# A change to a kernel

A Trainium2 kernel in raw Bass. Each change is traced through the code before it is run; then its result is given, and at the end why.

## The inputs

From the reference program:

~~~python
D_MODEL = 1024
BATCH = 1
SEQ = 512
DEPTH = 1
DEC_BATCH = 8
DEC_SEQ = 4
PAST_LEN = 4096
PAGE_SIZE = 128
RET_HEADS = 4
RET_QK_DIM = D_MODEL // 8
RET_V_DIM = D_MODEL // 4
RET_CHUNK = 128
RET_THETA = 10000.0
RET_QK = RET_HEADS * RET_QK_DIM
RET_V = RET_HEADS * RET_V_DIM
ATT_GROUPS = ((128, 1), (512, 4), (2048, 16))
N_GROUPS = 3
ATT_HEADS = 4
ATT_HEAD_DIM = 64
ROPE_DIM = ATT_HEAD_DIM // 4
ROPE_THETA = 500000.0
BAND_BLOCK = 128
ATT_W = N_GROUPS * ATT_HEADS * ATT_HEAD_DIM
ATT_OUT = ATT_HEADS * ATT_HEAD_DIM
D_FF = 2816
CONV_W = 3
EPS = 1e-6
IN_WIDTHS = (RET_QK, RET_QK, RET_V, RET_V, ATT_W, ATT_W, ATT_W, D_MODEL, D_MODEL)
D_IN = 2 * RET_QK + 2 * RET_V + 3 * ATT_W + 2 * D_MODEL
kernel_name = 'hybrid_retention_dilated_attn_convffn_step'
F32 = jnp.float32
_drawn_inputs = setup_inputs
def setup_inputs(seed: int = 0) -> dict:
    key = jax.random.key(seed)
    ks = jax.random.split(key, 24)
    nrm = jax.random.normal
    L = DEPTH
    def gain(k):
        return 1.0 + 0.02 * nrm(k, (L, D_MODEL), F32)
    def win_len(w):
        return min(w, PAST_LEN)
    return {
        'x_prompt': nrm(ks[0], (BATCH, SEQ, D_MODEL), F32),
        'x_sample': nrm(ks[1], (DEC_BATCH, DEC_SEQ, D_MODEL), F32),
        'cache_kv_g0': nrm(ks[2], (L, DEC_BATCH, win_len(ATT_GROUPS[0][0]), 2, ATT_HEADS, ATT_HEAD_DIM), F32),
        'cache_kv_g1': nrm(ks[3], (L, DEC_BATCH, win_len(ATT_GROUPS[1][0]), 2, ATT_HEADS, ATT_HEAD_DIM), F32),
        'cache_kv_g2': nrm(ks[4], (L, DEC_BATCH, win_len(ATT_GROUPS[2][0]), 2, ATT_HEADS, ATT_HEAD_DIM), F32),
        'state_ret': 0.5 * nrm(ks[5], (L, DEC_BATCH, RET_HEADS, RET_QK_DIM, RET_V_DIM), F32),
        'state_conv': nrm(ks[6], (L, DEC_BATCH, CONV_W - 1, 2 * D_FF), F32),
        'norm_mix_pre': gain(ks[7]),
        'w_in': nrm(ks[8], (L, D_MODEL, D_IN), F32) * D_MODEL ** -0.5,
        'w_branch_ret': nrm(ks[9], (L, RET_V, D_MODEL), F32) * RET_V ** -0.5,
        'w_branch_attn': nrm(ks[10], (L, ATT_OUT, D_MODEL), F32) * ATT_OUT ** -0.5,
        'w_out': nrm(ks[11], (L, D_MODEL, D_MODEL), F32) * D_MODEL ** -0.5,
        'norm_mix_post': gain(ks[12]),
        'norm_ffn_pre': gain(ks[13]),
        'w_ffn_up': nrm(ks[14], (L, D_MODEL, 2 * D_FF), F32) * D_MODEL ** -0.5,
        'conv_w': nrm(ks[15], (L, CONV_W, 2 * D_FF), F32) * CONV_W ** -0.5,
        'conv_b': 0.02 * nrm(ks[16], (L, 2 * D_FF), F32),
        'w_ffn_down': nrm(ks[17], (L, D_FF, D_MODEL), F32) * D_FF ** -0.5,
        'norm_ffn_post': gain(ks[18]),
    }
def setup_inputs(seed=0):
    import zlib
    import numpy as np
    out = dict(_drawn_inputs(seed))
    spreads = {}
    factors = {'norm_mix_post': 3.51, 'norm_ffn_pre': 2.754, 'conv_b': 3.427, 'norm_ffn_post': 5.004}
    for name, (base, spread) in spreads.items():
        noise = np.random.default_rng([zlib.crc32(name.encode()), seed]).standard_normal(out[name].shape)
        drawn = base * np.exp(spread * noise) if base else spread * noise
        out[name] = __import__('jax').numpy.asarray(drawn.astype(out[name].dtype))
    for name, factor in factors.items():
        out[name] = (out[name] * factor).astype(out[name].dtype)
    return out
~~~

## The kernel

This version passes the check below. Parts that the changes do not touch are left out, as marked.

~~~python
import itertools
import math
from contextlib import ExitStack
import numpy as np
import concourse.bass as bass
from concourse import mybir
D = 1024
KT = D // 128
SEQ = 512
NB = 8
DT = 4
TS = NB * DT
NTOK = SEQ + TS
HALF = NTOK // 2
TILES = 5
PAST = 4096
RH, DK, DV, CHUNK = 4, 128, 256, 128
# ... lines 18 to 20 left out
FT = DFF // 128
# ... lines 22 to 24 left out
S_RET, S_ATT, S_RG, S_GB, S_GA = 0, 16, 34, 42, 58
BA_SLOTS = (S_GA + 7, S_GA + 9)
GA_SLOTS = (*range(S_GA, S_GA + 7), S_GA + 8)
S_OUT = S_GA + 10
S_UP = S_OUT + 8
S_DN = S_UP + 2 * FT
NSLOT = S_DN + FT
BA_W = 256
BLOCKS = ([(S_RET + 4 * n, 4, 2, 512) for n in range(4)] + [(S_ATT + 4 * n, 4, 2, 512) for n in range(4)]
          + [(S_ATT + 16, 2, 4, 256)]
# ... lines 35 to 43 stand in the diff
    return 128 if i < 4 else TS
def cols(i):
    return slice(128 * i, 128 * i + rows(i))
def band_blocks(qb):
    return range(max(qb - 1, 0), qb + 1)
def score_width(qb):
    return 64 * (qb + 1) + 128 * len(band_blocks(qb))
MASK_AT = tuple(sum(score_width(q) for q in range(qb)) for qb in range(5))
# ... lines 52 to 57 left out
def psum_uses():
    order = []
    for i in range(TILES):
        for half in range(2):
# ... lines 62 to 85 left out
        for half in range(2):
            order.append((("h2", i, half), 5 + (2 * p + half) % 3))
    order += [(("cv", j), 5 + j) for j in range(3)]
    seen, out = {}, {}
    for key, bank in order:
        out[key] = (bank, seen.get(bank, 0))
        seen[bank] = seen.get(bank, 0) + 1
    return out
USES = psum_uses()
# ... lines 95 to 107 left out
def constant_tables():
# ... lines 109 to 129 left out
    for qb in range(4):
        key, tile = np.arange(32 * (qb + 1))[None] % 32, np.arange(32 * (qb + 1))[None] // 32
        past = (tile < qb) | (key <= q)
        masks += [np.where(past, 0.0, NEG), np.where(past & ((q - key) % 4 == 0), 0.0, NEG)]
        at_ = 4 * q + r
# ... lines 135 to 161 left out
GAMMA_CHUNK = [float(x) for x in np.exp(log_decay() * CHUNK)]
GAMMA_STEP = [float(x) for x in np.exp(log_decay() * DT)]
def build_layer(nc, a, o):
    F, R = mybir.dt.float32, mybir.dt.float32r
# ... lines 166 to 168 left out
    def sb(name, at, shape, dt=F):
        return nc.alloc_sbuf_tensor_at(name, shape, dt, offset=base + 4 * at)
# ... lines 171 to 188 left out
    ss_n, rt_n, rs_n = (col(90 + 15 * k, 15) for k in range(3))
    eps = col(135, 1)
    ss_h = col(136, 5)
    assert CR_N <= 2304
    X = (STAT + 144 + 7) // 8 * 8
    ATT = X + 17168
    SCR = ATT + 10368
# ... lines 196 to 253 left out
    kvv = [sb(f"kvv{n}", place, [128, 3, DT, 256]) for n, place in enumerate((ATT, X + 4352, V0 + 4352, ATT + 6528))]
    kvw = [sb(f"kvw{b}", SCR + 3840 + 256 * b if b < 6 else X + 8288 + 256 * (b - 6), [128, 256]) for b in range(NB)]
    assert SCR + 3840 + 6 * 256 <= SCR + 5376 and X + 7808 + NG * 160 <= X + 8288 and X + 8800 <= V0
    srow = sb("srow", X + 7808, [128, NG, 160])
    at = SCR
# ... lines 259 to 261 left out
    qbd = [sb(f"qbd{g}", place, [128, 2, 128]) for g, place in enumerate((8704, 8960, V0 + 7424))]
# ... lines 263 to 265 left out
    aosf = sb("aosf", at, [128, 2, 32]); at += 64
    assert at <= SCR + 3840
    MT = ATT
    mTh = sb("mTh", MT, [128, KT, NTOK], R)
    mTl = sb("mTl", MT + 4352, [128, KT, NTOK], R)
    mTs = sb("mTs", MT + 8704, [128, KT, TS])
    mtmp = sb("mtmp", SCR, [128, 3, NTOK])
    xo = sb("xo", X, [128, TILES, D])
# ... lines 274 to 280 stand in the diff
    apart_hi = {S_OUT + 4: sb("apart_hi0", ATT + 9216, [128, SLOT], R), S_OUT + 6: sb("apart_hi1", X + 12288, [128, SLOT], R),
                S_OUT + 7: sb("apart_hi2", X + 13312, [128, SLOT], R)}
    apart_lo = {S_OUT + 4: sb("apart_lo0", SCR + 6912, [128, SLOT], R), S_OUT + 6: sb("apart_lo1", X + 14336, [128, SLOT], R),
                S_OUT + 7: sb("apart_lo2", X + 15360, [128, SLOT], R)}
    assert SCR + 6912 + SLOT <= END and ATT + 9216 + SLOT <= SCR
    fTh = sb("fTh", X + 5120, [128, FT * NTOK], R)
    fTl = sb("fTl", X + 17088, [128, FT * NTOK], R)
    fTs = sb("fTs", X + 29056, [128, FT * TS])
# ... lines 289 to 296 left out
    fo = sb("fo", 0, [128, TILES, D])
    gfin = sb("gfin", 5120, [128, D])
    fjunk = sb("fjunk", U0, [128, D])
# ... lines 300 to 310 left out
    P = [ctx.enter_context(nc.psum_tensor(f"bank{n}", [128, 512], F)) for n in range(8)]
    def sem(name):
        return ctx.enter_context(nc.semaphore(name))
    w_raw = [sem(f"w_raw{n}") for n in range(2)]
    w_hi, w_lo, w_used, w_seen = sem("w_hi"), sem("w_lo"), sem("w_used"), sem("w_seen")
    b_full = sem("b_full")
    b_free = [sem(f"b_free{i}") for i in range(TILES)]
# ... lines 318 to 325 left out
    g2_in, gfin_in, cvs_in = sem("g2_in"), sem("gfin_in"), sem("cvs_in")
# ... lines 327 to 346 left out
    q_in = [sem(f"q_in{n}") for n in range(3)]
    s_step, pads_ready, qbd_ready, v_used, s_probs = (sem("s_step"), sem("pads_ready"), sem("qbd_ready"),
                                                     sem("v_used"), sem("s_probs"))
    s_max, s_exp, o_row, os_hi, os_lo = (sem(n) for n in ("s_max", "s_exp", "o_row", "os_hi", "os_lo"))
    branch_done = sem("branch_done")
    mix_sum, mix_hi, mix_lo = sem("mix_sum"), sem("mix_hi"), sem("mix_lo")
    n_sq, n_rt, x2_ready, h_ready = sem("n_sq"), sem("n_rt"), sem("x2_ready"), sem("h_ready")
# ... lines 354 to 360 stand in the diff
    def emptied(eng, key):
        bank, n = USES[key]
        eng.wait_ge(bank_free[bank], n + 1)
    def filled(eng, key):
        bank, n = USES[key]
        eng.wait_ge(bank_full[bank], n + 1)
        return P[bank]
    def w_halves(s):
        if S_OUT <= s < S_OUT + 4:
            return out_split[s - S_OUT][:, 0, :], out_split[s - S_OUT][:, 1, :]
# ... lines 371 to 376 left out
    def turned_views(bi, b, i):
        n = rows(i)
        src = b[:, 0:4 * n].rearrange("p (k n) -> p k n", k=4)
# ... lines 380 to 395 left out
    def _(sp):
# ... lines 397 to 400 left out
        sp.dma_start(gpre[:], a["norm_mix_pre"].broadcast_to([128, D])).then_inc(gpre_in, 16)
# ... lines 402 to 411 left out
        def load(slot):
            for j in range(2):
                sp.wait_ge(w_lo, slot + (j - 1))
                sp.wait_ge(w_seen, slot + (j - 1))
# ... lines 416 to 449 left out
        for p, i in enumerate(LAST_ORDER):
            dst = o["y_prompt"][0, 128 * i:128 * i + 128, :] if i < 4 else o["y_sample"].rearrange("b t d -> (b t) d")
            parts = ((0, 512), (512, 1024)) if p == TILES - 1 else ((0, 1024),)
            for c0, c1 in parts:
                sp.wait_ge(y_ready, 2 * p + c1 // 512)
                sp.dma_start(dst[:, c0:c1], fo[0:rows(i), i, c0:c1]).then_inc(y_out, 16)
        sp.wait_ge(y_out, 16 * (TILES + 1))
    @block.gpsimd
    def _(pool):
        steps = [0]
        def step(ins):
            steps[0] += 1
            ins.then_inc(pool_step, 1)
            pool.wait_ge(pool_step, steps[0])
# ... lines 464 to 480 left out
        def store_prompt(which, g, prompt, signal):
            order = "(p n) h d -> p n (h d)" if which and g else "(n p) h d -> p n (h d)"
            dst = o[f"p_kv_g{g}"][0, 0, :, which].rearrange(order, p=128)
            pool.dma_start(dst, prompt[:, 4 - min(GROUPS[g][0], SEQ) // 128:4]).then_inc(signal, 16)
        pool.wait_ge(w_used, 2)
# ... lines 486 to 643 left out
    def _(act):
        steps = [0]
        def step(ins):
            steps[0] += 1
            ins.then_inc(act_step, 1)
            act.wait_ge(act_step, steps[0])
        def w_split(s):
            act.wait_ge(w_raw[s % 2], 16 * (s // 2 + 1))
            if S_OUT <= s <= S_OUT + 4 or s == S_UP:
                act.wait_ge(w_used, GA_SLOTS[7] + 1)
            elif s == S_OUT + 5:
                act.wait_ge(w_used, BA_SLOTS[1] + 1)
            elif s in (S_OUT + 6, S_OUT + 7):
                act.wait_ge(mix_sum, KT)
            elif s >= 2:
                act.wait_ge(w_used, s - 1)
            nc.scalar.activation(w_halves(s)[0], wraw[:, s % 2, :], ACT.Copy).then_inc(w_hi, 1)
        def split_evac(key, Th, Ts, k0, i):
# ... lines 662 to 665 left out
            ins = nc.scalar.activation(Th[:, k0:k0 + 4, c], src, ACT.Copy)
            if i == 4 and Ts is not None:
                ins = nc.scalar.activation(Ts[:, k0:k0 + 4, :], src, ACT.Copy)
# ... lines 669 to 674 left out
        def sample_rows(b, width, dst, scales):
            quarter = width // 4
            ends, at_ = [], 0
# ... lines 678 to 680 left out
            for j in range(4):
                scale = next(s for end, s in ends if quarter * (j + 1) <= end)
                ins = nc.scalar.activation(dst[:, quarter * j:quarter * j + quarter], b[32 * j:32 * j + TS, 0:quarter],
                                           ACT.Copy, scale=scale)
            return ins
        def evac_block(bi, dst, sample_dst, scales):
            tile_end(bi, 4)
            sample_rows(P[4], BLOCKS[bi][3], sample_dst, scales).then_inc(b_free[4], 1)
            for i in range(4):
                tile_end(bi, i)
                at_ = 0
                for w, scale in scales:
                    ins = nc.scalar.activation(dst(i)[:, at_:at_ + w], P[i][:, at_:at_ + w], ACT.Copy, scale=scale)
                    at_ += w
                ins.then_inc(b_free[i], 1)
        def turn_evac(bi, i):
            b = filled(act, ("t", bi, i))
            for to, of in turned_views(bi, b, i):
                ins = nc.scalar.activation(to, of, ACT.Copy)
# ... lines 700 to 758 left out
        def outputs_evac(c):
# ... lines 760 to 764 left out
            for h in range(RH):
# ... lines 766 to 769 left out
                nc.scalar.activation(rjunk[:], vt[:, c, DV * h:DV * h + DV], ACT.Square,
                                     accum_out=ss_r[:, 4 * c + h:4 * c + h + 1]).then_inc(on_sq, 1)
        def values_hi(h):
# ... lines 773 to 776 left out
            for block_ in (0, 2):
                ins = nc.scalar.activation(vs3[TS * block_:TS * block_ + TS], vs[0:TS, DV * h:DV * h + DV], ACT.Copy)
# ... lines 779 to 783 left out
        def sample_square(h):
            emptied(act, ("Os", h))
            act.wait_ge(on_sq, 5 * h + 4)
            nc.scalar.activation(rjunk[0:TS], vs[0:TS, DV * h:DV * h + DV], ACT.Square,
                                 accum_out=ss_r[0:TS, 16 + h:17 + h]).then_inc(on_sq, 1)
# ... lines 789 to 834 left out
        for s in range(8):
# ... lines 836 to 840 left out
            act.wait_ge(w_used, S_RG + s + 1)
            if s >= 4:
                act.wait_ge(r_lo, s - 3)
            for half in range(2):
                ins = nc.scalar.activation(gt[:, s % 4, HALF * half:HALF * half + HALF], P[2 * (s % 2) + half][:, 0:HALF],
                                           ACT.Tanh, scale=0.5)
            ins.then_inc(e_ready, 1)
# ... lines 848 to 872 left out
        for s in range(16):
# ... lines 874 to 881 left out
            if s % 2 == 0:
                act.wait_ge(w_used, S_GB + s + 1)
# ... lines 884 to 886 left out
                nc.scalar.activation(gexp[:, HALF:NTOK], P[1][:, 0:HALF], ACT.Tanh, scale=0.5).then_inc(a_free[0], 1)
        def sample_exp():
            act.wait_ge(s_max, 1)
            nc.scalar.activation(srow[:], srow[:], ACT.Exp, bias=nm[:, 0:1], accum_out=den[:, 0:1]).then_inc(s_exp, 1)
# ... lines 891 to 912 left out
        def gate_a(n):
            act.wait_ge(w_used, GA_SLOTS[n] + 1)
            p = n % 2
            nc.scalar.activation(sga[:, n, 0:HALF], P[2 * p][:, 0:HALF], ACT.Tanh, scale=0.5)
            nc.scalar.activation(sga[:, n, HALF:NTOK], P[2 * p + 1][:, 0:HALF], ACT.Tanh, scale=0.5).then_inc(a_free[p], 1)
        for n in range(KT - 1):
# ... lines 919 to 924 left out
            w_split(S_GA + n + 2)
# ... lines 926 to 932 left out
        w_split(BA_SLOTS[1])
        mix_high(3)
        w_split(S_OUT)
        gate_a(7)
        mix_high(4)
        w_split(S_OUT + 1)
        mix_high(5)
        mix_high(6)
        w_split(S_OUT + 2)
        mix_high(7)
        w_split(S_OUT + 3)
# ... lines 944 to 973 stand in the diff
            i = NORM_ORDER[p]
            r = rows(i)
            if i < 4:
                tile_end(BLK_OUT + 1, i)
                src = P[i][:, :]
            else:
                b = filled(act, ("os",))
# ... lines 981 to 996 stand in the diff
                                 ).then_inc(n_rt, 1)
        def hidden_hi(p):
            for half in range(2):
                split_evac(("h2", NORM_ORDER[p], half), T1h, None, 4 * half, NORM_ORDER[p])
# ... lines 1001 to 1016 stand in the diff
        def columns(at, n, j):
            q, t1 = n % 2, 2 * n + j + 1
            act.wait_ge(w_used, at * 2 + (S_UP + t1))
            act.wait_ge(conv_done, at * 2 + t1)
            act.wait_ge(tail_done, at * 2 + t1)
            u_s = ub[:, q, j, 2 + SEQ:].rearrange("p (b t) -> p b t", t=6)
            nc.scalar.activation(ub[:, q, j, 2:258], P[2 * j][:, 0:256], ACT.Copy)
            nc.scalar.activation(u_s[:, :, 2:6], P[2 * j][:, 256:288].rearrange("p (b t) -> p b t", t=4), ACT.Copy)
            nc.scalar.activation(ub[:, q, j, 258:2 + SEQ], P[2 * j + 1][:, 0:256], ACT.Copy).then_inc(u_evac[j], 1)
        def up_split(at, n, j):
            act.wait_ge(w_raw[j], at * 16 + 16 * ((S_UP + 2 * n + 2 + j) // 2 + 1))
# ... lines 1028 to 1031 left out
        def product_hi(at, n):
# ... lines 1033 to 1035 left out
            place = (lambda x, w: bass.ds(x, w)) if not isinstance(at, int) else (lambda x, w: slice(x, x + w))
# ... lines 1037 to 1057 left out
        for s in range(2 * n):
# ... lines 1059 to 1062 left out
            if s == 2 * n - 1:
                tile_end(BLK_DN + 1, 4)
                sample_rows(P[4], 512, fo[0:TS, 4, 512:1024], ((512, 1.0),)).then_inc(b_free[4], 1)
# ... lines 1066 to 1069 left out
    def _(pe):
# ... lines 1071 to 1076 left out
        def turn(key, srcs, n, m=128):
            b, full = open_bank(key)
            for k, src in enumerate(srcs):
                last = nc.tensor.transpose(b[0:m, k * n:(k + 1) * n], src, ident[0:n, 0:n])
            last.then_inc(full, 1)
        def b_block(bi, Th, Tl, Ts, between=None, ready=None, operand=None, opening=None, tail=1, ahead=0):
            first, n, per, w = BLOCKS[bi]
            quarter = w // 4
            def part(i, k, slot, kk):
                st, sp_ = k == 0, k == n * per - 1
                if k == 0:
                    if ready:
                        ready(i)
                    if bi:
                        pe.wait_ge(b_free[i], bi)
# ... lines 1092 to 1096 left out
            def sample_part(s):
# ... lines 1098 to 1101 left out
                if s == 0:
                    if ready:
                        ready(4)
                    if bi:
                        pe.wait_ge(b_free[4], bi)
                made = []
                for kk in range(per):
                    k = s * per + kk
                    for j in range(4):
                        at_ = kk * w + quarter * j
# ... lines 1112 to 1115 left out
            for s in range(n):
# ... lines 1117 to 1119 left out
                if not late:
                    for both in pair:
                        made = sample_part(both)
                    if s % 2 == 0 and s + 2 >= n:
                        made[-1].then_inc(b_full, 1)
# ... lines 1125 to 1139 left out
                if s == n - 1 or late:
                    for i in tiles:
# ... lines 1142 to 1144 left out
                        if s == n - 1 and i != 3:
                            last.then_inc(b_full, 1)
# ... lines 1147 to 1178 left out
        def turn_wide(key, src, i, par):
            for half in range(2):
                turn((key, i, half), [src[0:rows(i), par, 128 * k:128 * k + 128] for k in range(4 * half, 4 * half + 4)],
                     rows(i))
# ... lines 1183 to 1192 left out
        def scores(c):
# ... lines 1194 to 1196 left out
            b, full = open_bank(("S", c))
# ... lines 1198 to 1200 left out
            if c == 0:
                b, full = open_bank(("Ss",))
# ... lines 1203 to 1205 left out
        def outputs(c):
# ... lines 1207 to 1210 left out
            for j in range(2):
                b, full = open_bank(("O", c, j))
# ... lines 1213 to 1219 left out
        def updates(c, j):
            pe.wait_ge(kd_ready, c + 1)
            b, full = open_bank(("U", c, j))
# ... lines 1223 to 1256 left out
        def sample_states(h, pairs):
            for p in pairs:
                b, full = open_bank(("Us", h, p))
# ... lines 1260 to 1313 left out
        def att_turn(n):
            qb = n // 2
            deep = 32 * (qb + 1)
            for e in range(2):
                pe.wait_ge(probs, 2 * n + e + 1)
                b, full = open_bank(("pt", n, e))
                for g in range(2):
                    nc.tensor.transpose(b[0:deep, 128 * g:128 * g + 128], sc[:, e, deep * g:deep * g + deep], ident)
                for k in range(len(band_blocks(qb))):
                    at_ = 2 * deep + 128 * k
                    last = nc.tensor.transpose(b[:, 256 + 128 * k:384 + 128 * k], sc[:, e, at_:at_ + 128], ident)
                last.then_inc(full, 1)
        def att_values(n):
            qb, hp = n // 2, n % 2
            deep = 32 * (qb + 1)
            b, full = open_bank(("o", n))
# ... lines 1330 to 1336 left out
            for g in (1, 2):
                for r in range(4):
                    for e in range(2):
                        h = 256 * g + 64 * (2 * hp + e)
                        at_ = 128 * (g - 1) + 32 * r
# ... lines 1342 to 1348 left out
        for s in range(16):
# ... lines 1350 to 1362 left out
            if s % 2 == 0:
                a_tile(slot, T1h, T1l, KT, 0, middle).then_inc(w_used, 1)
            else:
                a_tile(slot, rTh, rTl, KT, 2, middle).then_inc(w_used, 1)
        def sample_scores():
# ... lines 1368 to 1370 left out
            b, full = open_bank(("sn",))
# ... lines 1372 to 1374 left out
            last.then_inc(full, 1)
# ... lines 1376 to 1379 left out
        def sample_values(e, g):
# ... lines 1381 to 1384 left out
            b, full = P[7], bank_full[7]
# ... lines 1386 to 1392 left out
            else:
# ... lines 1394 to 1396 left out
                for t in range(DT):
                    for q in range(4):
                        bb, n = 2 * q + e, first + q
                        at_ = 32 * (4 * bb + t)
# ... lines 1401 to 1403 left out
            if e == 1 and g == NG - 1:
# ... lines 1405 to 1408 left out
                last.then_inc(full, 1)
# ... lines 1410 to 1419 left out
        for n in range(KT - 1):
# ... lines 1421 to 1426 left out
            a_tile(S_GA + n, T1h, T1l, KT, 2 * (n % 2), (lambda n=n: ga_middle(n))).then_inc(w_used, 1)
            for e, g in {2: ((0, 1),), 3: ((1, 0),), 4: ((1, 1),), 5: ((1, 2),)}.get(n, ()):
                sample_values(e, g)
        def branch(n):
            slot, w0 = BA_SLOTS[n // 4], BA_W * (n % 4)
            pe.wait_ge(w_lo, slot + 1)
            for half in range(2):
                b, full = open_bank(("ba", n, half))
# ... lines 1435 to 1442 left out
                last.then_inc(full, 1)
        def branch_slot_done(n):
            emptied(pe, ("ba", n, 1))
            pe.sem_inc(w_used, 1)
        def out_sample(bi, s, b):
            first, n, per, w = BLOCKS[bi]
            slot, quarter = first + s, w // 4
            pe.wait_ge(w_raw[slot % 2], 16 * (slot // 2 + 1))
            for kk in range(per):
                k = s * per + kk
                for j in range(4):
                    at_ = kk * w + quarter * j
                    last = mm(b[32 * j:32 * j + TS, 0:quarter], mTs[:, k, :], wraw[:, slot % 2, at_:at_ + quarter],
                              start=k == 0, stop=k == n * per - 1)
            return last
        def out_tile(bi, i, s, seen=0, full=False):
            first, n, per, w = BLOCKS[bi]
            hi, lo = w_halves(first + s)
            for kk in range(per):
                k = s * per + kk
                Wh, Wl = hi[:, kk * w:(kk + 1) * w], lo[:, kk * w:(kk + 1) * w]
                one = mm(P[i][:, 0:w], mTh[:, k, cols(i)], Wh, start=k == 0, stop=False)
                if seen and kk == 0:
                    one.then_inc(w_seen, seen)
                if full and kk == 0:
                    one.then_inc(b_full, 1)
                mm(P[i][:, 0:w], mTh[:, k, cols(i)], Wl, start=False, stop=False)
                last = mm(P[i][:, 0:w], mTl[:, k, cols(i)], Wh, start=False, stop=k == n * per - 1)
            return last
        def second_sample(s):
            b, full = P[5], bank_full[5]
            if s == 0:
                open_bank(("os",))
            last = out_sample(BLK_OUT + 1, s, b)
# ... lines 1477 to 1491 stand in the diff
                    else:
                        last.then_inc(w_used, 4)
        def gate_middle():
            branch(2)
            branch(3)
        pe.wait_ge(os_lo, 1)
        branch(0)
# ... lines 1499 to 1501 left out
        a_tile(GA_SLOTS[7], T1h, T1l, KT, 2, gate_middle, closes=1).then_inc(w_used, 1)
# ... lines 1503 to 1506 left out
        for i in range(5):
            pe.wait_ge(b_free[i], BLK_OUT)
        out_step(0)
        branch(6)
        branch(7)
        out_step(1)
        branch_slot_done(7)
# ... lines 1514 to 1537 stand in the diff
        def up_half(j, half):
            at_, width = UP_HALVES[half]
            dst = P[2 * j + half][:, 0:width]
            c = slice(at_, at_ + width)
            for k in range(KT):
                cut = slice(128 * k, 128 * k + 128)
                Wh, Wl = whi[:, j, cut], wlo[:, j, cut]
                mm(dst, Wh, T1h[:, k, c], start=k == 0, stop=False)
                mm(dst, Wh, T1l[:, k, c], start=False, stop=False)
                last = mm(dst, Wl, T1h[:, k, c], start=False, stop=k == KT - 1)
            return last
        def head_ready_for(p):
            for half in range(2):
                emptied(pe, ("h2", NORM_ORDER[p], half))
        head_ready_for(2)
        head_ready_for(1)
        pe.wait_ge(b_free[0], BLK_OUT + 2)
        pe.wait_ge(b_free[2], BLK_OUT + 2)
        pe.wait_ge(w_lo, S_UP + 1)
# ... lines 1557 to 1560 left out
        pe.wait_ge(w_lo, S_UP + 2)
        up_half(1, 0)
        turn_hidden(TILES - 1)
        pe.wait_ge(b_free[1], BLK_OUT + 2)
        pe.wait_ge(b_free[3], BLK_OUT + 2)
        pe.wait_ge(b_free[4], BLK_OUT + 2)
        head_ready_for(TILES - 2)
        head_ready_for(TILES - 1)
        up_half(0, 1).then_inc(w_used, 1)
        up_half(1, 1).then_inc(w_used, 1)
        def up_pair(at, n):
            for j in range(2):
                pe.wait_ge(w_lo, at * 2 + (S_UP + 2 * n + j + 1))
                pe.wait_ge(u_evac[j], at + (n + 1))
                up_half(j, 0)
                up_half(j, 1).then_inc(w_used, 1)
# ... lines 1577 to 1590 left out
        def turn18(s):
            key, at_ = ("cv", s // 4), 128 * (s % 4)
# ... lines 1593 to 1604 left out
    def _(dve):
        v = nc.vector
        steps = [0]
        def step(ins):
            steps[0] += 1
            ins.then_inc(dve_step, 1)
            dve.wait_ge(dve_step, steps[0])
        def w_split(s):
            dve.wait_ge(w_hi, s + 1)
            hi, lo = w_halves(s)
            v.tensor_tensor(lo, wraw[:, s % 2, :], hi.bitcast(F), ALU.subtract).then_inc(w_lo, 1)
# ... lines 1616 to 1623 left out
        def norm_scale(out, x, root, rs, gain):
            step(v.reciprocal(rs, root))
            return v.scalar_tensor_tensor(out, x, rs, gain, ALU.mult, ALU.mult)
        rope_tiles = [0]
        def rope(bi):
            buf = RBk if bi == BLK_RK else RBq
            for i in range(TILES):
                r = rows(i)
                dve.wait_ge(b_free[i], bi + 1)
# ... lines 1633 to 1635 left out
                if bi in (BLK_RQ, BLK_RK):
# ... lines 1637 to 1646 left out
                    v.tensor_tensor(buf[0:r, i, :], ropet[0:r, 0, :], ropet[0:r, 1, :], ALU.add).then_inc(rope_done, 1)
                else:
# ... lines 1649 to 1658 left out
                    v.tensor_tensor(x, tc, tn, ALU.add).then_inc(rope_done, 1)
        dve.wait_ge(gpre_in, 16)
        for i in range(TILES + 1):
            if i < TILES:
# ... lines 1663 to 1666 left out
                norm_scale(xn[0:r, i % 2, :], xin[0:r, i, :], rt_x[0:r, i:i + 1], rs_x[0:r, i:i + 1], gpre[0:r]).then_inc(x_norm, 1)
# ... lines 1668 to 1688 left out
        def state_update(c, j):
            key = ("U", c, j)
            b = filled(dve, key)
            for e in range(2):
                h = 2 * j + e
                src = b[:, DV * e:DV * e + DV]
                if c == 0:
                    ins = v.tensor_copy(state[:, h, :], src)
                else:
                    ins = v.scalar_tensor_tensor(state[:, h, :], state[:, h, :], GAMMA_CHUNK[h], src, ALU.mult, ALU.add)
# ... lines 1699 to 1708 left out
        def scaled_outputs(g):
            for i in range(TILES):
                src = vt[:, i, :] if i < 4 else vs[0:TS, :]
                for h in (2 * g, 2 * g + 1):
                    c = slice(DV * h, DV * h + DV)
                    ins = v.tensor_scalar(src[:, c], src[:, c], rs_r[0:rows(i), 4 * i + h:4 * i + h + 1], None, ALU.mult)
# ... lines 1715 to 1721 left out
        def sample_outputs(h):
# ... lines 1723 to 1727 left out
            for p in range(1, 4):
                ins = v.tensor_tensor(out, b[32 * p:32 * p + TS, 0:DV], out, ALU.add)
# ... lines 1730 to 1732 left out
        def turn_evac(bi, i):
            b = filled(dve, ("t", bi, i))
            for to, of in turned_views(bi, b, i):
                ins = v.tensor_copy(to, of)
# ... lines 1737 to 1788 left out
        for s in range(8):
            w_split(S_RG + s + 2)
            dve.wait_ge(e_ready, s + 1)
            for half in range(2):
                c = slice(HALF * half, HALF * half + HALF)
                ins = v.scalar_tensor_tensor(gt[:, s % 4, c], gt[:, s % 4, c], 1.0, P[2 * (s % 2) + half][:, 0:HALF],
                                             ALU.add, ALU.mult)
            ins.then_inc(a_free[s % 2], 1)
# ... lines 1797 to 1805 left out
        def score_max(n):
# ... lines 1807 to 1810 left out
            for e in range(2):
                key = ("s", n, e)
                b = filled(dve, key)
                v.tensor_tensor_reduce(out=sc[:, e, 0:w], in0=b[:, 0:w], in1=cav("amask")[:, MASK_AT[qb]:MASK_AT[qb] + w],
                                       scale=1.0, scalar=NEG, op0=ALU.add, op1=ALU.max,
                                       accum_out=mx[:, e, 0:1]).then_inc(bank_free[USES[key][0]], 1)
                emptied(dve, key)
                v.tensor_scalar(nm[:, e:e + 1], mx[:, e, 0:1], -1.0, None, ALU.mult).then_inc(maxed, 1)
        def normalise(n):
            w = score_width(n // 2)
            for e in range(2):
                dve.wait_ge(exped, 2 * n + e + 1)
                step(v.reciprocal(rden[:, e:e + 1], den[:, e:e + 1]))
                v.tensor_scalar(sc[:, e, 0:w], sc[:, e, 0:w], rden[:, e:e + 1], None, ALU.mult).then_inc(probs, 1)
# ... lines 1825 to 1836 left out
        for s in range(16):
# ... lines 1838 to 1845 left out
            if s % 2:
                dve.wait_ge(w_used, S_GB + s + 1)
# ... lines 1848 to 1851 left out
        def sample_softmax():
# ... lines 1853 to 1860 left out
            v.tensor_scalar(nm[:, 0:1], rden[:, 0:1], -1.0, None, ALU.mult).then_inc(s_max, 1)
            dve.wait_ge(s_exp, 1)
            step(v.reciprocal(rden[:, 1:2], den[:, 0:1]))
            v.tensor_scalar(srow[:], srow[:], rden[:, 1:2], None, ALU.mult).then_inc(s_probs, 1)
        def sample_own_head():
            b = filled(dve, ("sv",))
            v.tensor_tensor(osel[:], b[:, 0:256].rearrange("p (h d) -> p h d", h=AH),
                            cav("hsel").unsqueeze(2).broadcast_to([128, AH, HD]), ALU.mult).then_inc(bank_free[7], 1)
            emptied(dve, ("sv",))
            v.tensor_reduce(orow[:], osel[:].rearrange("p h d -> p d h"), AX.X, ALU.add).then_inc(o_row, 1)
# ... lines 1871 to 1882 left out
        def mix_low(n):
            p = n % 3
            dve.wait_ge(mix_hi, n + 1)
            v.scalar_tensor_tensor(mTl[:, n, :], mtmp[:, p, :], 0.5, mTh[:, n, :].bitcast(F), ALU.mult, ALU.subtract
                                   ).then_inc(mix_lo, 1)
        def branch_gated(n):
            if n >= 3:
                dve.wait_ge(mix_lo, n - 2)
# ... lines 1891 to 1898 left out
            v.tensor_tensor(mtmp[:, n % 3, :], mtmp[:, n % 3, :], mixr[:, n, :], ALU.add).then_inc(mix_sum, 1)
# ... lines 1900 to 1905 left out
        w_split(BA_SLOTS[1])
        mix_low(2)
        branch_gated(4)
        w_split(S_OUT)
# ... lines 1910 to 1912 left out
        w_split(S_OUT + 1)
        mix_low(5)
        branch_gated(6)
        branch_gated(7)
        mix_low(6)
        w_split(S_OUT + 2)
        mix_low(7)
        w_split(S_OUT + 3)
        def half_means(count):
# ... lines 1922 to 1976 stand in the diff
        dve.sem_inc(f_lo, 1)
        with dve.Fori(0, up_loop) as it:
            for q in range(2):
                for j in range(2):
                    t1 = 2 * q + j + 1
                    dve.wait_ge(w_hi, it * 4 + (S_UP + t1 + 2))
                    v.tensor_tensor(wlo[:, j, :], wraw[:, j, :], whi[:, j, :].bitcast(F), ALU.subtract).then_inc(w_lo, 1)
                    tile = it * 2 + (q + FT * j)
# ... lines 1985 to 1990 left out
                    v.tensor_scalar(cb[:, j, 0:CW], ub[:, q, j, 2:UW], tap(2), tap(3), ALU.mult, ALU.add).then_inc(conv_tap, 1)
                    dve.wait_ge(conv_tap, it * 8 + (2 * t1 - 1))
                    v.scalar_tensor_tensor(cb[:, j, 0:CW], ub[:, q, j, 1:UW - 1], tap(1), cb[:, j, 0:CW], ALU.mult, ALU.add
# ... lines 1994 to 2000 left out
                v.tensor_tensor(cb[:, 0, 0:CW], cb[:, 0, 0:CW], cb[:, 1, 0:CW], ALU.mult).then_inc(f_done, 1)
# ... lines 2002 to 2008 left out
        def conv_rows(j):
            key = ("cv", j)
            b = filled(dve, key)
            at_ = 512 * j
            w = min(512, FT // 2 * 128 - at_)
            v.tensor_copy(cvrow[:, at_:at_ + w], b[:, 0:w]).then_inc(bank_free[USES[key][0]], 1)
        first, n = BLOCKS[BLK_DN][:2]
        for s in range(2 * n):
# ... lines 2017 to 2022 left out
            if 0 <= s - (2 * n - 1 - TILES) < TILES:
                i = s - (2 * n - 1 - TILES)
                dve.wait_ge(half_sq, 2 * TILES)
                dve.wait_ge(gfin_in, 16)
                step(v.tensor_tensor(fo[0:rows(i), i, 0:512], fo[0:rows(i), i, 0:512], gfin[0:rows(i), 0:512], ALU.mult))
        for p, i in enumerate(LAST_ORDER):
            r = rows(i)
            rs = rs_n[0:r, 10 + i:11 + i]
# ... lines 2031 to 2035 left out
            for half in range(2):
                c = slice(512 * half, 512 * half + 512)
                v.scalar_tensor_tensor(fo[0:r, i, c], fo[0:r, i, c], rs, xo[0:r, i, c], ALU.mult, ALU.add).then_inc(y_ready, 1)
# ... lines 2039 to 2089 left out
~~~

## The check

Each version is built for the chip and then run in the instruction-level simulator with its race detector on. The run must end, and the outputs must be finite and agree with the reference within bounds. A version can fail by a data race, a semaphore race, a deadlock, NaN or inf, wrong values, a read of memory that it has not written, or a refusal by the build. The simulator fills memory that was never written with NaN and refuses most reads of bytes that still belong to an earlier tile.

## Change 1, to the kernel above

~~~diff
--- before.py
+++ after.py
@@ -35,9 +35,9 @@
           + [(S_OUT + 4 * n, 4, 2, 512) for n in range(2)] + [(S_DN + 11 * n, 11, 2, 512) for n in range(2)])
 BLK_RQ, BLK_RK, BLK_RV, BLK_AQ, BLK_AQK, BLK_AK, BLK_AV, BLK_AV2, BLK_OUT, BLK_DN = 0, 1, 2, 4, 5, 6, 7, 8, 9, 11
 ROPE_BLOCKS = (BLK_RQ, BLK_RK, BLK_AQ, BLK_AQK, BLK_AK)
-NORM_ORDER = (4, 0, 1, 2, 3)
+NORM_ORDER = (0, 4, 1, 2, 3)
 LAST_ORDER = (4, 0, 1, 2, 3)
-ROOTS = {key: n + 1 for n, key in enumerate((("m", 0), ("m", 1), ("h", 0), ("h", 1), ("m", 2), ("h", 2), ("m", 3), ("h", 3), ("m", 4), ("h", 4)))}
+ROOTS = {key: n + 1 for n, key in enumerate((("m", 0), ("m", 1), ("h", 0), ("m", 2), ("h", 1), ("h", 2), ("m", 3), ("h", 3), ("m", 4), ("h", 4)))}
 HEAD_COLS = {0: slice(0, 128), 1: slice(128, 256), 4: slice(256, 288), 2: slice(288, 416), 3: slice(416, 544)}
 UP_HALVES = ((0, 288), (288, 256))
 def rows(i):
@@ -274,7 +274,7 @@
     xr = sb("xr", X + 5120, [128, TILES, D])
     gpost = sb("gpost", X + 10240, [128, D])
     gffn = sb("gffn", X + 11264, [128, D])
-    tmpn = sb("tmpn", SCR + 1200, [128, 2, D])
+    qjunk = sb("qjunk", SCR + 1200, [128, 3, 512])
     hn = sb("hn", SCR + 3248, [128, 2, D])
     njunk = sb("njunk", SCR + 5296, [128, D])
     out_split = [sb(f"out_split{n}", 2 * SLOT * n, [128, 2, SLOT], R) for n in range(4)]
@@ -354,7 +354,7 @@
     u_evac = [sem(f"u_evac{n}") for n in range(2)]
     conv_done, tail_done, head_ready, conv_tap = sem("conv_done"), sem("tail_done"), sem("head_ready"), sem("conv_tap")
     gelu_done, f_done, f_hi, f_lo = sem("gelu_done"), sem("f_done"), sem("f_hi"), sem("f_lo")
-    half_sq, half_bias, x_scaled = sem("half_sq"), sem("half_bias"), sem("x_scaled")
+    half_sq, half_bias, x_gain, x_half = sem("half_sq"), sem("half_bias"), sem("x_gain"), sem("x_half")
     y_sq, y_rt, y_ready = sem("y_sq"), sem("y_rt"), sem("y_ready")
     y_out = sem("y_out")
     cv_out = sem("cv_out")
@@ -944,30 +944,24 @@
         def out_evac(i):
             tile_end(BLK_OUT, i)
             nc.scalar.activation(xo[:, i, 0:512], P[i][:, :], ACT.Copy).then_inc(b_free[i], 1)
-        def half_square(i):
+        def half_square(i, at_):
             r = rows(i)
             act.wait_ge(b_free[i], BLK_OUT + 1)
-            nc.scalar.activation(njunk[0:r, 0:512], xo[0:r, i, 0:512], ACT.Square, accum_out=ss_h[0:r, i:i + 1]
+            nc.scalar.activation(njunk[0:r, at_:at_ + 512], xo[0:r, i, 0:512], ACT.Square, accum_out=ss_h[0:r, i:i + 1]
                                  ).then_inc(half_sq, 1)
         w_split(S_OUT + 4)
         tile_end(BLK_OUT, 4)
         sample_rows(P[4], 512, xo[0:TS, 4, 0:512], ((512, 1.0),)).then_inc(b_free[4], 1)
         w_split(S_OUT + 5)
         out_evac(0)
-        out_evac(1)
         w_split(S_OUT + 6)
         out_evac(2)
-        out_evac(3)
-        half_square(4)
-        act.wait_ge(half_sq, 1)
-        half_square(0)
+        half_square(4, 0)
+        half_square(0, 512)
         w_split(S_OUT + 7)
-        for i in (1, 2, 3):
-            act.wait_ge(half_sq, i + 1)
-            half_square(i)
+        w_split(S_UP)
         act.wait_ge(half_sq, TILES)
         step(nc.scalar.activation(njunk[:, 0:1], eps[:, 0:1], ACT.Sqrt))
-        w_split(S_UP)
         for j in range(2):
             act.sem_inc(u_evac[j], 1)
         def mixed_root(p):
@@ -981,16 +975,17 @@
                 sample_rows(b, 512, xo[0:TS, 4, 512:1024], ((512, 1.0),)).then_inc(b_free[4], 1)
                 act.wait_ge(b_free[4], BLK_OUT + 2)
                 act.sem_inc(bank_free[5], 1)
-                act.wait_ge(half_bias, 1)
                 src = xo[0:r, 4, 512:1024]
             nc.scalar.activation(njunk[0:r, 512:1024], src, ACT.Square, accum_out=ss_n[0:r, i:i + 1]).then_inc(n_sq, 1)
+            if p == 0:
+                act.wait_ge(half_bias, 1)
             act.wait_ge(n_sq, ROOTS["m", p])
             nc.scalar.activation(rt_n[0:r, i:i + 1], ss_n[0:r, i:i + 1], ACT.Sqrt, scale=1.0 / D, bias=ss_h[0:r, i:i + 1]
                                  ).then_inc(n_rt, 1)
         def hidden_root(p):
             i = NORM_ORDER[p]
             r = rows(i)
-            act.wait_ge(x2_ready, p + 1)
+            act.wait_ge(x2_ready, 2 * p + 2)
             nc.scalar.activation(njunk[0:r], xo[0:r, i, :], ACT.Square, accum_out=ss_n[0:r, 5 + i:6 + i]).then_inc(n_sq, 1)
             act.wait_ge(n_sq, ROOTS["h", p])
             nc.scalar.activation(rt_n[0:r, 5 + i:6 + i], ss_n[0:r, 5 + i:6 + i], ACT.Sqrt, scale=1.0 / D, bias=eps[0:r, 0:1]
@@ -1001,16 +996,16 @@
         mixed_root(0)
         mixed_root(1)
         hidden_root(0)
+        mixed_root(2)
         hidden_root(1)
-        mixed_root(2)
         hidden_hi(0)
         hidden_root(2)
         hidden_hi(1)
         mixed_root(3)
+        w_split(S_UP + 1)
         hidden_hi(2)
         hidden_root(3)
         mixed_root(4)
-        w_split(S_UP + 1)
         hidden_hi(3)
         hidden_root(4)
         hidden_hi(4)
@@ -1477,15 +1472,18 @@
             last.then_inc(full if s == 3 else w_seen, 1)
         def out_step(s):
             pe.wait_ge(mix_lo, 2 * s + 2)
-            last = out_sample(BLK_OUT, s, P[4])
-            last.then_inc(b_full if s == 3 else w_seen, 1)
-            if s == 3:
+            if s < 3:
+                out_sample(BLK_OUT, s, P[4]).then_inc(w_seen, 1)
+            else:
                 second_sample(0)
             pe.wait_ge(w_lo, S_OUT + s + 1)
             for i in range(4):
-                if s == 3 and i == 3:
+                if s == 2 and i == 1:
+                    pe.wait_ge(mix_lo, KT)
+                    out_sample(BLK_OUT, 3, P[4]).then_inc(b_full, 1)
+                if s == 3 and i == 1:
                     second_sample(1)
-                last = out_tile(BLK_OUT, i, s, seen=1 if s == 3 and i == 0 else 0)
+                last = out_tile(BLK_OUT, i, s, seen=1 if s == 2 and i == 1 else 0)
                 if s == 3:
                     if i < 3:
                         last.then_inc(b_full, 1)
@@ -1514,24 +1512,27 @@
         out_step(2)
         out_step(3)
         def turn_hidden(p):
-            pe.wait_ge(h_ready, p + 1)
-            turn_wide("h2", hn, NORM_ORDER[p], p % 2)
+            i = NORM_ORDER[p]
+            for half in range(2):
+                pe.wait_ge(h_ready, 2 * p + half + 1)
+                turn(("h2", i, half), [hn[0:rows(i), p % 2, 128 * k:128 * k + 128] for k in range(4 * half, 4 * half + 4)],
+                     rows(i))
         def out_rows(p, turned):
             i = NORM_ORDER[p]
             pe.wait_ge(b_free[i], BLK_OUT + 1)
             for s in range(4):
-                if p == 1:
+                if p == 0:
+                    if s in (1, 3):
+                        second_sample(2 + s // 2)
                     pe.wait_ge(w_lo, S_OUT + 4 + s + 1)
-                if p == 1 and s < 2:
-                    second_sample(2 + s)
                 if s in turned:
                     turn_hidden(turned[s])
-                last = out_tile(BLK_OUT + 1, i, s, full=p == 1 and s == 0, seen=1 + S_DN - S_UP if p == 1 and s == 1 else 0)
+                last = out_tile(BLK_OUT + 1, i, s, full=p == 0 and s == 0, seen=1 + S_DN - S_UP if p == 0 and s == 3 else 0)
             if i == 3:
                 last.then_inc(w_used, 4)
             else:
                 last.then_inc(b_full, 1)
-        out_rows(1, {})
+        out_rows(0, {})
         out_rows(2, {})
         out_rows(3, {1: 0, 3: 1})
         out_rows(4, {2: 2})
@@ -1922,55 +1923,89 @@
             dve.wait_ge(half_sq, count)
             v.tensor_scalar(ss_h[:, 0:4], ss_h[:, 0:4], 1.0 / D, EPS, ALU.mult, ALU.add)
             v.tensor_scalar(ss_h[0:TS, 4:5], ss_h[0:TS, 4:5], 1.0 / D, EPS, ALU.mult, ALU.add).then_inc(half_bias, 1)
-        def scaled(out, x, i, at_, gain, signal):
+        def out_evac(i):
+            if i < 3:
+                dve.wait_ge(b_full, 4 * BLK_OUT + 2 + i)
+            else:
+                dve.wait_ge(w_used, S_OUT + 4)
+            v.tensor_copy(xo[:, i, 0:512], P[i][:, :]).then_inc(b_free[i], 1)
+        def half_square(i):
+            dve.wait_ge(b_free[i], BLK_OUT + 1)
+            v.scalar_tensor_tensor(qjunk[:, i - 1, :], xo[:, i, 0:512], 1.0, xo[:, i, 0:512], ALU.mult, ALU.mult,
+                                   accum_out=ss_h[:, i:i + 1]).then_inc(half_sq, 1)
+        def first_gain(i):
             r = rows(i)
-            rs = rs_n[0:r, at_ + i:at_ + i + 1]
-            step(v.reciprocal(rs, rt_n[0:r, at_ + i:at_ + i + 1]))
-            src = P[i][:, :] if i < 4 else x[0:r, 4, 512:1024]
-            ins = v.scalar_tensor_tensor(out[0:r, 512:1024], src, rs, gain[0:r, 512:1024], ALU.mult, ALU.mult)
-            if i < 4:
-                ins.then_inc(b_free[i], 1)
-            v.scalar_tensor_tensor(out[0:r, 0:512], x[0:r, i, 0:512], rs, gain[0:r, 0:512], ALU.mult, ALU.mult
-                                   ).then_inc(signal, 1)
-        for s in range(S_OUT + 4, S_UP):
-            w_split(s)
-        half_means(TILES)
-        w_split(S_UP)
-        dve.wait_ge(g2_in, 32)
+            v.tensor_tensor(xo[0:r, i, 0:512], xo[0:r, i, 0:512], gpost[0:r, 0:512], ALU.mult).then_inc(x_gain, 1)
+        def second_gain(p):
+            i = NORM_ORDER[p]
+            r = rows(i)
+            dve.wait_ge(n_sq, ROOTS["m", p])
+            src = P[i][:, :] if i < 4 else xo[0:r, 4, 512:1024]
+            v.tensor_tensor(xo[0:r, i, 512:1024], src, gpost[0:r, 512:1024], ALU.mult).then_inc(b_free[i] if i < 4 else x_gain, 1)
         def mixed(p):
             i = NORM_ORDER[p]
             r = rows(i)
+            rs = rs_n[0:r, i:i + 1]
             dve.wait_ge(n_rt, ROOTS["m", p])
-            scaled(tmpn[:, p % 2, :], xo, i, 0, gpost, x_scaled)
+            step(v.reciprocal(rs, rt_n[0:r, i:i + 1]))
             dve.wait_ge(x_again[i], 16)
-            dve.wait_ge(x_scaled, p + 1)
-            v.tensor_tensor(xo[0:r, i, :], tmpn[0:r, p % 2, :], xr[0:r, i, :], ALU.add).then_inc(x2_ready, 1)
-        def hidden(p):
+            if i < 4:
+                dve.wait_ge(b_free[i], BLK_OUT + 2)
+            dve.wait_ge(x_gain, (1, 4, 4, 6, 6)[p])
+            for half in range(2):
+                c = slice(512 * half, 512 * half + 512)
+                v.scalar_tensor_tensor(xo[0:r, i, c], xo[0:r, i, c], rs, xr[0:r, i, c], ALU.mult, ALU.add).then_inc(x2_ready, 1)
+        def hidden_scale(p):
             i = NORM_ORDER[p]
             r = rows(i)
+            rs = rs_n[0:r, 5 + i:6 + i]
             dve.wait_ge(n_rt, ROOTS["h", p])
+            step(v.reciprocal(rs, rt_n[0:r, 5 + i:6 + i]))
             if p >= 2:
                 filled(dve, ("h2", NORM_ORDER[p - 2], 1))
-            norm_scale(hn[0:r, p % 2, :], xo[0:r, i, :], rt_n[0:r, 5 + i:6 + i], rs_n[0:r, 5 + i:6 + i], gffn[0:r]
-                       ).then_inc(h_ready, 1)
+            for half in range(2):
+                c = slice(512 * half, 512 * half + 512)
+                v.scalar_tensor_tensor(hn[0:r, p % 2, c], xo[0:r, i, c], rs, gffn[0:r, c], ALU.mult, ALU.mult).then_inc(h_ready, 1)
         def hidden_lo(p):
             for half in range(2):
                 split_evac(("h2", NORM_ORDER[p], half), T1h, T1l, 4 * half, NORM_ORDER[p])
+        w_split(S_OUT + 4)
+        w_split(S_OUT + 5)
+        out_evac(1)
+        w_split(S_OUT + 6)
+        out_evac(3)
+        for i in (1, 2, 3):
+            half_square(i)
+        w_split(S_OUT + 7)
+        half_means(TILES)
+        dve.wait_ge(half_bias, 1)
+        dve.wait_ge(g2_in, 32)
+        w_split(S_UP)
+        first_gain(0)
+        first_gain(4)
+        second_gain(0)
+        first_gain(1)
         mixed(0)
+        second_gain(1)
         mixed(1)
-        hidden(0)
-        hidden(1)
+        hidden_scale(0)
+        second_gain(2)
+        hidden_scale(1)
         mixed(2)
         hidden_lo(0)
-        hidden(2)
+        first_gain(2)
+        first_gain(3)
         hidden_lo(1)
+        hidden_scale(2)
+        second_gain(3)
         mixed(3)
         hidden_lo(2)
-        hidden(3)
+        w_split(S_UP + 1)
+        hidden_scale(3)
+        second_gain(4)
         mixed(4)
-        w_split(S_UP + 1)
         hidden_lo(3)
-        hidden(4)
+        hidden_scale(4)
         hidden_lo(4)
         dve.wait_ge(convp_in, 16)
         dve.sem_inc(conv_done, 4)
~~~

### Trace

1. Hunks in order.
- `NORM_ORDER` becomes (0,4,1,2,3) and `ROOTS` is renumbered.
- `tmpn` goes; `qjunk` [128,3,512] sits at SCR+1200.
- `x_scaled` goes; `x_gain` and `x_half` arrive.
- ACT keeps `out_evac` for tiles 0 and 2 and half squares for 4 and 0. `w_split(S_UP)` and the `half_bias` wait move, `hidden_root` waits on a doubled `x2_ready`, and the root order changes.
- PE moves `out_sample(BLK_OUT, 3)`, `second_sample(1..3)` and the `seen` increments, and doubles `h_ready`.
- DVE gains `out_evac` 1 and 3, squares 1 to 3, in-place gains in `xo`, and an earlier `w_split(S_UP + 1)`.

2. Roots. The table gives m0=1, m1=2, h0=3, m2=4, h1=5, h2=6, m3=7, h3=8, m4=9, h4=10. ACT calls mixed 0, mixed 1, hidden 0, mixed 2, hidden 1, hidden 2, mixed 3, hidden 3, mixed 4, hidden 4. Only ACT increments `n_sq` and `n_rt`, so each count names one instruction.

3. `b_full`. Nine blocks precede `BLK_OUT`, so the base is 36. The sample increment (37) now comes in `out_step(2)` before tile 1, and `out_step(3)` gives tiles 0, 1, 2 as 38, 39, 40. DVE waits `4 * BLK_OUT + 2 + i`, 39 for i=1. Tile 3 uses `w_used`: S_OUT after `branch_slot_done(7)`, then +4, the value DVE waits for. In `out_rows(0)` the first matmul gives 41, then tiles 0, 1, 2 give 42 to 44, in the same tile order as before.

4. `w_seen` and raw buffers. `load` waits for `slot + (j - 1)`; reading it as loading slot X needs both counts at X-1. Samples of steps 0 to 2 give S_OUT+3. `out_sample(BLK_OUT, 3)` signals `b_full`, and the next matmul `seen=1 if s == 2 and i == 1` gives S_OUT+4; the Trainium skill's tensor engine page has matmuls complete in program order, so that read is finished. `second_sample(0)` and `(1)` give +5 and +6, `second_sample(2)` at s=1 gives +7, and the jump at s=3 follows `second_sample(3)`. Each increment follows its slot's sample read.

5. Does the early sample lack data? It reads `mTs` for k=6 and 7. `pe.wait_ge(mix_lo, KT)` stands immediately before it, the same value 8 that step 3 demanded. DVE reaches `mix_low(7)` after `w_split(S_OUT + 2)`, which needs only steps already issued. No cycle.

6. Loader cycle at S_UP. ACT's `w_split(S_UP)` now precedes the half-square wait. Raw S_UP needs `w_lo` at S_OUT+7, from DVE `w_split(S_OUT + 6)`, and `w_seen` at S_OUT+7, from `second_sample(2)`. That PE point needs `b_free[0]` from ACT's earlier `out_evac(0)` and `w_lo` S_OUT+5. ACT's squares for 4 and 0 are issued before, so DVE's `half_means` can finish too.

7. Memory of `qjunk`. It spans SCR+1200 to SCR+2736, below `hn` at SCR+3248. `mtmp` ends at SCR+1632, so 432 words overlap. DVE first writes there after `b_full` 39, which follows PE's `mix_lo` 8, itself after the last `mix_low` and its `mix_hi`. Both readers of `mtmp` are finished. Rows `i - 1` are disjoint.

8. Half squares. `half_sq` gets two from ACT and three from DVE; both waits ask for `TILES`, so every increment is needed and none can stand in for another. ACT's two writes to `njunk` use 0:512 and 512:1024. `half_square(2)` on DVE reads ACT's evacuation after `b_free[2]` at BLK_OUT+1. The product x·1.0·x with `accum_out` should be the row sum; the Trainium skill does not say which reduction this operation's accumulator performs, so a little doubt stays.

9. Bias. ACT waits `half_bias` after the first Square and before the first Sqrt that reads `ss_h`; the first Square touches neither. All later roots follow it.

10. `x_gain`, all on DVE: first_gain(0)=1, first_gain(4)=2, first_gain(1)=3, second_gain(1) (tile 4)=4, first_gain(2)=5, first_gain(3)=6. `mixed` waits (1,4,4,6,6). p=0 needs 1; p=1 needs 2 and 4; p=2 (tile 1) needs 3; p=3 needs 5; p=4 needs 6. Upper halves of tiles below 4 are closed by `b_free[i]` at BLK_OUT+2. The vector page warns that the drain does not make a same-engine read safe; these waits supply that order.

11. Collision on P[i] between ACT's Square and DVE's `second_gain`? `dve.wait_ge(n_sq, ROOTS["m", p])` sits before the read. For tile 4 the same wait orders ACT's read of `xo` before the in-place write. `first_gain` overwrites lower halves after `half_sq` 5. PE reuses P[0..3] only after BLK_OUT+2, signalled by that read.

12. First trip. `mixed(0)` adds 2 to `x2_ready`; `hidden_root(0)` waits 2. `hidden_scale(0)` waits `n_rt` 3. PE in `out_rows(3)` at s=1 waits `h_ready` 1, then 2. Bank 5 was released by ACT in `mixed_root(1)`, already issued.

13. Middle. `hidden_scale(1)` needs root 5; ACT does mixed 2 (tile 1, from `out_rows(2)`, which needs no hidden turn) and hidden 1 (x2_ready 4, already given). `turn_hidden(1)` then gets h_ready 4. `hidden_root(2)` needs 6 from `mixed(2)`, issued before `hidden_lo(0)`. `hn` parity 0 is overwritten after the wait on p=0's half 1.

14. Could ACT's earlier `w_split(S_UP + 1)` deadlock? It waits `w_used` ≥ S_UP, given when `out_rows(4)` ends. That row waits for `turn_hidden(2)`: h_ready 6 from `hidden_scale(2)`, needing root 6, before this split on ACT. With the h2 bank formula applied by p, banks 6 and 7 need p=0 and p=1 emptied; hidden_hi(0), hidden_hi(1) and both lows come earlier. The row ends, the split runs, then `hidden_hi(2)`. DVE places `hidden_lo(2)` before its split, matching ACT only in needing later ACT work that needs no DVE step in between.

15. Last trip. `hidden_root(3)` needs x2_ready 8 from `mixed(3)`. `second_gain(4)` needs n_sq 9 from `mixed_root(4)`, after `hidden_root(3)`. `mixed(4)` makes 10. Columns 0 to 287 still need tiles 0, 4, 1, which are p=0 to 2, so `head_ready_for` still fits. Lines 1557 to 1560 are left out.

16. Left-out waits on `x2_ready` or `h_ready` in the load queue would now be met early; none is printed. `x_half` is merely unused.

17. Weighing. Counts, banks and queue orders all close. The riskiest new access is DVE's PSUM read in `second_gain`, closed by `dve.wait_ge(n_sq, ROOTS["m", p])`. The residue is the accumulator's meaning and unseen waits on doubled counters. The forecast is a pass.

Verdict before the run: it passes the check (chance of passing: 80 in 100).

### Result

The version passed the check. It also gave the right result on a Trainium2 chip.

## Why change 1 passed

A near version failed with a data race:

~~~text
RaceCondition: Single-core race (core 0)
READ(stat_57) without proper synchronization with prior op WRITE(stat_57) which is DVE instruction #568, but this READ is only synchronized with DVE instructions through #567.
Prior Instruction I-9193 : DVE TensorScalarPtr wait:S[half_sq]>=5 out=[dt.float32@stat_57_set+136:[[144, 128], [1, 4]]] in=[dt.float32@stat_57_set+136:[[144, 128], [1, 4]], 0.0009765625, 0.000001] op0=AluOpType.mult reverse0=False op1=AluOpType.add reverse1=False apply_transpose=False is_tensor_scalar_addr=False is_scalar_tensor_tensor=False is_tensor_tensor_scan=False negate_second_output=False 
[cut]
~~~

From that version to this one:

~~~diff
--- before.py
+++ after.py
@@ -976,7 +976,8 @@
                 act.wait_ge(b_free[4], BLK_OUT + 2)
                 act.sem_inc(bank_free[5], 1)
-                act.wait_ge(half_bias, 1)
                 src = xo[0:r, 4, 512:1024]
             nc.scalar.activation(njunk[0:r, 512:1024], src, ACT.Square, accum_out=ss_n[0:r, i:i + 1]).then_inc(n_sq, 1)
+            if p == 0:
+                act.wait_ge(half_bias, 1)
             act.wait_ge(n_sq, ROOTS["m", p])
             nc.scalar.activation(rt_n[0:r, i:i + 1], ss_n[0:r, i:i + 1], ACT.Sqrt, scale=1.0 / D, bias=ss_h[0:r, i:i + 1]
~~~

The fragile place is the bias of the first root. `half_means` rewrites `ss_h[:, 0:4]` in place, and the Sqrt in `mixed_root` reads `bias=ss_h[0:r, i:i + 1]`.

With `NORM_ORDER` starting at 4, a wait inside the tile-4 branch ran before any root. The new order starts at tile 0, which takes the `if i < 4` branch. A wait left in the other branch would come only at p=1, after the first Sqrt. This version has `if p == 0:` then `act.wait_ge(half_bias, 1)` outside the branches, before that Sqrt. The later roots follow on the same queue.

The near version kept the wait in the tile-4 branch. Its message names the DVE write at `stat_57_set+136`, four columns, factor 0.0009765625 = 1/1024, after `S[half_sq]>=5`: the first `tensor_scalar` of `half_means`. The reader is cut off; it is likely tile 0's Sqrt, ordered after that DVE queue only through #567, one short of #568.

The rule comes from the message and the code: a read on another engine needs a wait that covers the write. ACT's own `n_sq` wait covers its Square, not DVE's write.

The trace in hindsight. The forecast was right. Step 9 decided it: it places the `half_bias` wait after the first Square and before the first Sqrt that reads `ss_h`. Step 17 ranks the PSUM read in `second_gain` as riskiest, while the near version broke at the bias. The counts recompute: `b_full` 37 to 44, `x_gain` 1 to 6, an overlap of 432 words, roots 1 to 10. Step 8's doubt about the accumulator is settled by the pass and the chip's right result. Step 16's unseen waits on the doubled counters caused no failure. Step 15 leaves its omitted lines unjudged, and step 4 rests partly on a reading of the load rule.

To carry over. When a processing order is permuted, check each wait that sits inside a branch for one particular tile and covers a write that other tiles read too: if that tile no longer comes first, the wait, or another that covers the write, must stand ahead of the first reader on that engine.
